# A change to a kernel

A Trainium2 kernel in Tile for eight cores. Each change is traced through the code before it is run; then its result is given, and at the end why.

## The inputs

From the reference program:

~~~python
D_MODEL = 1024
BATCH = 1
SEQ = 512
DEPTH = 2
N_ATT_HEADS = 8
HEAD_DIM = 64
ATT_W = N_ATT_HEADS * HEAD_DIM
N_IDX_HEADS = 4
IDX_DIM = HEAD_DIM
INDEX_TOPK_MAX = 256
Q_BLOCK = 128
D_SSM = D_MODEL
SSM_HEAD_DIM = 64
N_SSM_HEADS = D_SSM // SSM_HEAD_DIM
N_GROUPS = 2
D_STATE = 128
CONV_K = 4
CHUNK = 128
CONV_CH = D_SSM + 2 * N_GROUPS * D_STATE
ROPE_THETA = 10000.0
EPS = 1e-6
NEG = -1e30
IN_SIZES = (ATT_W, HEAD_DIM, HEAD_DIM, ATT_W,
            N_IDX_HEADS * IDX_DIM, IDX_DIM, N_IDX_HEADS,
            D_SSM, CONV_CH, N_SSM_HEADS,
            D_MODEL, D_MODEL)
N_IN = sum(IN_SIZES)
kernel_name = 'hybrid_dsa_ssd_gated_merge_adaln'
_drawn_inputs = setup_float32
def setup_float32(seed: int = 0) -> dict:
    key = jax.random.key(0)
    ks = jax.random.split(key, 16)
    f32 = jnp.float32
    x = jax.random.normal(ks[0], (BATCH, SEQ, D_MODEL), f32)
    c = jax.random.normal(ks[1], (BATCH, D_MODEL), f32)
    w_ada = jax.random.normal(ks[2], (DEPTH, D_MODEL, 3 * D_MODEL), f32) * (0.5 * D_MODEL ** -0.5)
    b_ada = jax.random.normal(ks[3], (DEPTH, 3 * D_MODEL), f32) * 0.02
    norm_g = 1.0 + 0.05 * jax.random.normal(ks[4], (DEPTH, D_MODEL), f32)
    w_in = jax.random.normal(ks[5], (DEPTH, D_MODEL, N_IN), f32) * D_MODEL ** -0.5
    conv_w = jax.random.normal(ks[6], (DEPTH, CONV_K, CONV_CH), f32) * CONV_K ** -0.5
    conv_b = jax.random.normal(ks[7], (DEPTH, CONV_CH), f32) * 0.02
    dt0 = jnp.exp(jax.random.uniform(ks[8], (DEPTH, N_SSM_HEADS), f32, math.log(1e-3), math.log(1e-1)))
    dt_bias = dt0 + jnp.log(-jnp.expm1(-dt0))
    a_log = jnp.log(jax.random.uniform(ks[9], (DEPTH, N_SSM_HEADS), f32, 1.0, 16.0))
    d_skip = 1.0 + 0.1 * jax.random.normal(ks[10], (DEPTH, N_SSM_HEADS), f32)
    ssm_norm_g = 1.0 + 0.05 * jax.random.normal(ks[11], (DEPTH, D_SSM), f32)
    w_branch_a = jax.random.normal(ks[12], (DEPTH, ATT_W, D_MODEL), f32) * ATT_W ** -0.5
    w_branch_s = jax.random.normal(ks[13], (DEPTH, D_SSM, D_MODEL), f32) * D_SSM ** -0.5
    w_out = jax.random.normal(ks[14], (DEPTH, D_MODEL, D_MODEL), f32) * D_MODEL ** -0.5
    final_g = 1.0 + 0.05 * jax.random.normal(ks[15], (D_MODEL,), f32)
    return {'x': x, 'c': c, 'w_ada': w_ada, 'b_ada': b_ada, 'norm_g': norm_g, 'w_in': w_in,
            'conv_w': conv_w, 'conv_b': conv_b, 'dt_bias': dt_bias, 'a_log': a_log, 'd_skip': d_skip,
            'ssm_norm_g': ssm_norm_g, 'w_branch_a': w_branch_a, 'w_branch_s': w_branch_s,
            'w_out': w_out, 'final_g': final_g}
def setup_float32(seed=0):
    import zlib
    import numpy as np
    out = dict(_drawn_inputs(seed))
    spreads = {}
    factors = {'b_ada': 2.943, 'norm_g': 3.164, 'conv_b': 8.0, 'd_skip': 3.542, 'ssm_norm_g': 4.864}
    for name, (base, spread) in spreads.items():
        noise = np.random.default_rng([zlib.crc32(name.encode()), seed]).standard_normal(out[name].shape)
        drawn = base * np.exp(spread * noise) if base else spread * noise
        out[name] = __import__('jax').numpy.asarray(drawn.astype(out[name].dtype))
    for name, factor in factors.items():
        out[name] = (out[name] * factor).astype(out[name].dtype)
    return out
def setup_inputs():
    return {k: jnp.asarray(v).astype(jnp.bfloat16) for k, v in setup_float32(0).items()}
~~~

## The kernel

This version passes the check below.

~~~python
import numpy as np
import ml_dtypes
from concourse import mybir, bass
A = mybir.AluOpType
F = mybir.ActivationFunctionType
AX = mybir.AxisListType
BF = mybir.dt.bfloat16
F32 = mybir.dt.float32
F32R = mybir.dt.float32r
G8 = [list(range(8))]
def input_shard_spec():
    s = ("core_a", "core_b", "hbm")
    return {"x": (None, s, None), "w_ada": (None, None, s)}
def _tables():
    L, hd = 512, 64
    inv = 10000.0 ** (-np.arange(0, hd, 2, dtype=np.float32) / hd)
    ang = np.arange(L, dtype=np.float32)[:, None] * inv.astype(np.float32)[None, :]
    ang = np.concatenate([ang, ang], -1)
    cos, sin = np.cos(ang), np.sin(ang)
    sgn = np.concatenate([-np.ones(32), np.ones(32)]).astype(np.float32)
    rope = np.stack([cos, sin * sgn[None]], 1).astype(np.float32)
    ropeT = np.stack([cos.T, (sin * sgn[None]).T], 1)
    causal = np.where(np.arange(L)[None] <= np.arange(L)[:, None], -1e-30 * np.arange(L)[None], -1e30).astype(np.float32)
    k = np.arange(128)
    c = np.zeros((128, 5, 128), np.float32)
    c[:, 0] = np.eye(128)
    c[:, 1] = k[:, None] > k[None]
    c[:, 2] = k[:, None] <= k[None]
    c[:, 3] = np.where((k[:, None] % 64) == (k[None] % 64), -1e30, 0.0)
    c[:, 4] = np.where(k[:, None] > k[None], -1e30, 0.0)
    return rope, ropeT.astype(np.float32), causal, c
def kernel(tc, ins, outs):
    nc = tc.nc
    V, S, T, P, SY = nc.vector, nc.scalar, nc.tensor, nc.gpsimd, nc.sync
    rope_np, ropeT_np, causal_np, cst_np = _tables()
    rope_d = nc.inline_tensor(rope_np, "rope_tab")
    ropeT_d = nc.inline_tensor(ropeT_np, "ropeT_tab")
    causal_d = nc.inline_tensor(causal_np, "causal_tab")
    cst_d = nc.inline_tensor(cst_np.astype(ml_dtypes.bfloat16), "cst_tab")
    idf_d = nc.inline_tensor(np.eye(128, dtype=np.float32), "idf_tab")
    out = outs[0]
    pid = SY.partition_id()
    grpA = nc.scalar.partition_id() // 4
    w_in, conv_w, conv_b = ins["w_in"], ins["conv_w"], ins["conv_b"]
    from contextlib import ExitStack
    with ExitStack() as es:
        cp = es.enter_context(tc.sbuf_pool(name="const", bufs=1))
        wp = es.enter_context(tc.sbuf_pool(name="w", bufs=1))
        ap = es.enter_context(tc.sbuf_pool(name="act", bufs=1))
        pc = es.enter_context(tc.psum_pool(name="pc", bufs=4))
        pss = es.enter_context(tc.psum_pool(name="ps", bufs=4))
        def cps(name):
            return pc.tile([128, 512], F32, name=name, tag="c")
        def sps(name):
            return pss.tile([128, 512], F32, name=name, tag="s")
        def exchange(stream, *items):
            with tc.collective(replica_groups=G8, shared_outs=[d for d, *_ in items], sems=len(items), stream=stream) as cc:
                for i, (d, s_, kind, pat) in enumerate(items):
                    cc.remote_dma_broadcast_einops(d, s_, remote_sem=cc.sems[i], **{kind: pat})
                for i, (d, *_) in enumerate(items):
                    cc.wait_inc(cc.sems[i], 16, acquire=[d])
        AG = ("repeat", "R p f -> S p R f")
        A2A = ("rearrange", "R p (S f) -> S p R f")
        def load(dst, src, step):
            for k in range(0, dst.shape[1], step):
                SY.dma_start(out=dst[:, k:k + step], in_=src[:, k:k + step])
        def kp(src):
            return src.rearrange("(k p) n -> p k n", p=128)
        stg = cp.tile([72, 128], BF, name="stg")
        stb = cp.tile([48, 128], BF, name="stb")
        brow = cp.tile([1, 2, 3, 128], BF, name="brow")
        cst = cp.tile([128, 5, 128], BF, name="cst")
        SY.dma_start(out=stg[0:8, :], in_=ins["c"].rearrange("o (k p) -> (o k) p", p=128))
        SY.dma_start(out=cst[:, 0], in_=cst_d[:, 0, :])
        wada = [wp.tile([128, 8, 384], BF, name=f"wada{l}", tag="wada", bufs=1) for l in range(2)]
        load(wada[0], kp(ins["w_ada"][0]), 4)
        xr = ap.tile([64, 1024], BF, name="xr", tag="fc", bufs=5)
        S.dma_start(out=xr[:], in_=ins["x"][0])
        identf_t = cp.tile([128, 128], F32, name="identf")
        S.dma_start(out=identf_t[:], in_=idf_d[:, :])
        S.dma_start(out=stg[8:24, :], in_=ins["norm_g"].rearrange("l (k p) -> (l k) p", p=128))
        S.dma_start(out=stg[24:72, :], in_=ins["b_ada"].rearrange("l (k p) -> (l k) p", p=128))
        S.dma_start(out=cst[:, 1:5], in_=cst_d[:, 1:5, :])
        grp = pid // 4
        offs = [pid * 128, 1024 + grp * 128, 1280 + grp * 128]
        hp = cp.tile([128, 3, 2, 2], BF, name="hp")
        rope = cp.tile([64, 2, 64], F32, name="rope")
        causal = cp.tile([128, 256], F32, name="causal")
        ropeT = cp.tile([64, 2, 512], F32, name="ropeT")
        W = [{}, {}]
        def load_loc(l):
            w = W[l]
            wl = kp(w_in[l])
            w["loc"] = wp.tile([128, 8, 468], BF, name="wloc", tag="wloc", bufs=1)
            load(w["loc"][:, :, 0:324], wl[:, :, 1152:1476], 4)
            load(w["loc"][:, :, 324:452], wl[:, :, 512:640], 8)
            load(w["loc"][:, :, 452:468], wl[:, :, 4036:4052], 8)
        def load_bc(l):
            W[l]["bc"] = wp.tile([128, 8, 512], BF, name="wbc", tag="wbc", bufs=1)
            load(W[l]["bc"], kp(w_in[l])[:, :, 3524:4036], 4)
        def load_col(l, a, b):
            if a == 0:
                W[l]["col"] = wp.tile([128, 8, 640], BF, name="wcol", tag="wcol", bufs=1)
            for c0, o, n in [(0, 2500 + pid * 128, 128), (128, 1476 + pid * 128, 128), (256, pid * 64, 64), (320, 640 + pid * 64, 64),
                             (384, 4052 + pid * 128, 128), (512, 5076 + pid * 128, 128)][a:b]:
                load(W[l]["col"][:, :, c0:c0 + n], kp(w_in[l])[:, :, bass.ds(o, n)], 8 if l == 0 else 4)
        def load_out(l, nm):
            src = {"s": "w_branch_s", "a": "w_branch_a", "o": "w_out"}[nm]
            sv = kp(ins[src][l])
            t = wp.tile([128, sv.shape[1], 1024], BF, name="w" + nm, tag="wa" if nm == "a" else "wso", bufs=1)
            W[l][nm] = t
            for k in range(sv.shape[1]):
                for hf in range(2):
                    SY.dma_start(out=t[:, k, hf * 512:hf * 512 + 512], in_=sv[:, k, hf * 512:hf * 512 + 512])
        load_loc(0)
        SY.dma_start(out=rope[:], in_=rope_d[bass.ds(pid * 64, 64), :, :])
        gscr = cp.tile([1, 8], F32, name="gscr")
        gscb = cp.tile([1, 8], BF, name="gscb")
        def gate_on(apx):
            SY.dma_start(out=gscr[0:1, 0:1] if apx.dtype == F32 else gscb[0:1, 0:2], in_=apx)
        identf = identf_t[:]
        identb = cst[:, 0, :]
        u1b, t2b, negdup = cst[:, 1, :], cst[:, 2, :], cst[:, 3, :]
        onesf_t = cp.tile([128, 128], F32, name="onesf")
        P.memset(onesf_t[:], 1.0)
        onesf = onesf_t[:]
        maskz = cp.tile([128, 2, 256], BF, name="maskz")
        P.memset(maskz[:], 0.0)
        onesb = cp.tile([1, 512], BF, name="onesb")
        V.memset(onesb[:], 1.0)
        def trans(dst_ps, src, ident):
            T.transpose(dst_ps, src, ident)
        xT_ps = pc.tile([128, 8, 64], BF, name="xT_ps", tag="c")
        for k in range(8):
            trans(xT_ps[:, k], xr[:, k * 128:(k + 1) * 128], identb[0:64, 0:64])
        xT = ap.tile([128, 8, 64], F32, name="xT", tag="xT", bufs=2)
        V.tensor_copy(xT[:], xT_ps[:])
        sqr = ap.tile([64, 1024], BF, name="sqr", tag="fc", bufs=5)
        ssq0 = cp.tile([64, 1], F32, name="ssq0")
        S.activation(sqr[:], xr[:], F.Square, accum_out=ssq0[:])
        pT = pc.tile([128, 128], BF, name="pT", tag="c")
        trans(pT[:, 0:8], stg[0:8, :], identb[0:8, 0:8])
        cT = cp.tile([128, 8], F32, name="cT")
        V.tensor_copy(cT[:], pT[:, 0:8])
        th = cp.tile([128, 8], F32, name="th")
        S.activation(th[:], cT[:], F.Tanh, scale=0.5)
        sc = cp.tile([128, 8], F32, name="sc")
        V.tensor_scalar(th[:], th[:], 1.0, 0.5, A.add, A.mult)
        V.tensor_tensor(sc[:], th[:], cT[:], A.mult)
        schl = cp.tile([128, 8, 2], BF, name="schl")
        V.tensor_copy(schl[:, :, 0], sc[:])
        V.tensor_tensor(schl[:, :, 1], sc[:], schl[:, :, 0], A.subtract)
        moda = []
        def modulation(l):
            mps = pss.tile([128, 6], F32, name="mps", tag="s")
            for m in range(3):
                for k in range(8):
                    T.matmul(mps[:, m * 2:m * 2 + 2], lhsT=wada[l][:, k, m * 128:(m + 1) * 128], rhs=schl[:, k, :], start=(k == 0), stop=(k == 7))
            modl = cp.tile([128, 3], F32, name=f"modl{l}")
            V.tensor_reduce(modl[:], mps[:].rearrange("p (a b) -> p a b", b=2), axis=AX.X, op=A.add)
            ma = cp.tile([128, 8, 3], F32, name=f"moda{l}")
            exchange("m", (ma[:], modl[:], *AG))
            moda.append(ma)
        modulation(0)
        gate_on(moda[0][0:1, 0, 0:1])
        load_bc(0)
        prT_ps = pc.tile([128, 72], BF, name="prT_ps", tag="c")
        trans(prT_ps[:], stg[:], identb[0:72, 0:72])
        prT = cp.tile([128, 72], F32, name="prT")
        V.tensor_copy(prT[:], prT_ps[:])
        mod = cp.tile([128, 2, 24], F32, name="mod")
        A1 = cp.tile([128, 2, 8], F32, name="A1")
        gate = cp.tile([128, 2, 8], F32, name="gate")
        def mod_finish(l):
            V.tensor_tensor(mod[:, l].rearrange("p (r m) -> p r m", m=3), moda[l][:],
                            prT[:, 24 + 24 * l:48 + 24 * l].rearrange("p (r m) -> p r m", m=3), A.add)
            V.scalar_tensor_tensor(A1[:, l], mod[:, l, 8:16], 1.0, prT[:, 8 + 8 * l:16 + 8 * l], A.add, A.mult)
            V.tensor_scalar(gate[:, l], mod[:, l, 16:24], 0.5, None, A.mult)
        def late_params():
            ps_ = pc.tile([128, 48], BF, name="prB_ps", tag="c")
            trans(ps_[:], stb[:], identb[0:48, 0:48])
            V.tensor_copy(prB[:], ps_[:])
            V.tensor_copy(hpf[:], hp[:])
            S.activation(hpf[:, 1], hpf[:, 1], F.Exp)
            V.tensor_scalar(hpf[:, 1], hpf[:, 1], -1.0, None, A.mult)
            V.tensor_copy(Dc[0:64, :], hpf[0:64, 2, :, 0])
            V.tensor_copy(Dc[64:128, :], hpf[64:128, 2, :, 1])
            V.tensor_scalar(browh[:], brow[:], 0.5, None, A.mult)
        prB = cp.tile([128, 48], F32, name="prB")
        hpf = cp.tile([128, 3, 2, 2], F32, name="hpf")
        Dc = cp.tile([128, 2], F32, name="Dc")
        browh = cp.tile([1, 2, 3, 128], BF, name="browh")
        mhalf = cp.tile([128, 1], F32, name="mhalf")
        V.memset(mhalf[:], -0.5)
        def rs_bcast(ms_of, n, width, name):
            ms = ap.tile([64, width], F32, name=name + "ms", tag="ms")
            V.tensor_scalar(ms[:], ms_of, 1.0 / n, 1e-6, A.mult, A.add)
            rs = ap.tile([64, width], F32, name=name + "rs", tag="rs")
            P.tensor_tensor(rs[:], ms[:], mhalf[0:64, :].to_broadcast([64, width]), A.pow)
            return rs
        def bcast_rows(rs, width, name):
            rb = cps(name + "rb")
            for j in range(width):
                T.matmul(rb[:, j * 64:(j + 1) * 64], lhsT=rs[:, j:j + 1].to_broadcast([64, 128]), rhs=identf[0:64, 0:64], start=True, stop=True)
            return rb
        def colsum(sq, groups, name):
            rd = ap.tile([128, groups, 64], F32, name=name + "rd", tag="rd")
            V.tensor_reduce(rd[:], sq[:].rearrange("p (g k) f -> p g f k", g=groups), axis=AX.X, op=A.add)
            ssp = cps(name + "ss")
            for j in range(groups):
                T.matmul(ssp[0:64, j:j + 1], lhsT=rd[:, j], rhs=onesf[:, 0:1], start=True, stop=True)
            return ssp[0:64, 0:groups]
        def bc(apx):
            return apx.unsqueeze(2).to_broadcast([128, apx.shape[1], 64])
        def xnorm(xT, name):
            sq = ap.tile([128, 8, 64], F32, name="sq", tag="fc", bufs=5)
            S.activation(sq[:], xT[:], F.Square)
            return rs_bcast(colsum(sq, 1, name), 1024, 1, name)
        def split_hl(src, dst):
            V.tensor_copy(dst[:, 0], src)
            V.tensor_tensor(dst[:, 1], src, dst[:, 0], A.subtract)
        def projT(ps_tile, wt, c0, ncol, kk, rhs, np_):
            for c in range(ncol):
                n = 0
                for ps in range(np_):
                    for k in range(kk):
                        T.matmul(ps_tile[:, c * 64:(c + 1) * 64], lhsT=wt[:, k, c0 + c * 128:c0 + (c + 1) * 128], rhs=rhs[:, ps, k], start=(n == 0), stop=(n == np_ * kk - 1))
                        n += 1
        for l in range(2):
            hp_prec = l == 0
            AD = F32 if hp_prec else BF
            SD = F32R if hp_prec else BF
            npass = 2 if hp_prec else 1
            w = W[l]
            rs = rs_bcast(ssq0[:], 1024, 1, "n0") if l == 0 else xnorm(xT, "n1")
            if l == 0:
                rb = bcast_rows(rs, 1, "n0")
                xh = ap.tile([128, 8, 64], F32, name="xh", tag="fc", bufs=5)
                V.tensor_tensor(xh[:], xT[:], rb[:, 0:64].unsqueeze(1).to_broadcast([128, 8, 64]), A.mult)
                mod_finish(0)
            else:
                rb = bcast_rows(rs, 1, "n1")
                xh = ap.tile([128, 8, 64], F32, name="xh", tag="fc", bufs=5)
                V.tensor_tensor(xh[:], xT[:], rb[:, 0:64].unsqueeze(1).to_broadcast([128, 8, 64]), A.mult)
            h = ap.tile([128, 8, 64], F32, name="h", tag="fc", bufs=5)
            hl = ap.tile([128, 2, 8, 64], BF, name="hl", tag="hl")
            for e, a, b in ((V, 0, 4), (P, 4, 6)):
                e.tensor_tensor(h[:, a:b], xh[:, a:b], bc(A1[:, l, a:b]), A.mult)
                e.tensor_tensor(h[:, a:b], h[:, a:b], bc(mod[:, l, a:b]), A.add)
            for k in (6, 7):
                S.activation(h[:, k], xh[:, k], F.Identity, bias=mod[:, l, k:k + 1], scale=A1[:, l, k:k + 1])
            V.tensor_copy(hl[:, 0, 0:4], h[:, 0:4])
            S.activation(hl[:, 0, 4:8], h[:, 4:8], F.Copy)
            V.tensor_tensor(hl[:, 1], h[:], hl[:, 0], A.subtract)
            hall = [ap.tile([128, 8, 8, 64], BF, name=f"hall{i}", tag=f"hall{i}") for i in range(npass)]
            exchange("h", *[(hall[i][:].rearrange("p r k f -> p r (k f)"), hl[:, i].rearrange("p k f -> p (k f)"), *AG) for i in range(npass)])
            if l == 0:
                gate_on(hall[1][0:1, 0, 0, 0:2])
                load_col(0, 0, 2)
                for i in range(3):
                    SY.dma_start(out=stb[24 + i * 8:32 + i * 8, :], in_=conv_w.rearrange("l t c -> (l t) c")[:, bass.ds(offs[i], 128)])
                    SY.dma_start(out=brow[0:1, :, i, :], in_=conv_b[:, bass.ds(offs[i], 128)].unsqueeze(0))
                for i, n in enumerate(("dt_bias", "a_log", "d_skip")):
                    SY.dma_start(out=hp[:, i], in_=ins[n][:, bass.ds(pid * 2, 2)].unsqueeze(0).to_broadcast([128, 2, 2]))
                SY.dma_start(out=stb[0:16, :], in_=ins["ssm_norm_g"].rearrange("l (k p) -> (l k) p", p=128))
                SY.dma_start(out=stb[16:24, :], in_=ins["final_g"].rearrange("(k p) -> k p", p=128))
                for hf in range(2):
                    SY.dma_start(out=causal[hf * 64:hf * 64 + 64, :], in_=causal_d[bass.ds(pid * 64, 64), hf * 256:hf * 256 + 256])
                SY.dma_start(out=ropeT[:], in_=ropeT_d[:, :, :])
                load_col(0, 2, 6)
            loc = cps("loc")
            for ps in range(2):
                for k in range(8):
                    T.matmul(loc[0:64, 0:468], lhsT=hl[:, ps, k], rhs=w["loc"][:, k], start=(ps + k == 0), stop=(ps + k == 8))
            bcp = sps("bcp")
            projT(bcp, w["bc"], 0, 4, 8, hl, npass)
            def rope_rows(dst, src, nh, tag):
                s3 = src.rearrange("p (h d) -> p h d", d=64)
                B = ap.tile([64, nh, 64], F32, name="ropeB", tag=tag)
                V.tensor_tensor(dst, s3, rope[:, 0:1, :].to_broadcast([64, nh, 64]), A.mult)
                V.tensor_tensor(B[:, :, 0:32], s3[:, :, 32:64], rope[:, 1:2, 0:32].to_broadcast([64, nh, 32]), A.mult)
                V.tensor_tensor(B[:, :, 32:64], s3[:, :, 0:32], rope[:, 1:2, 32:64].to_broadcast([64, nh, 32]), A.mult)
                V.tensor_tensor(dst, dst, B[:], A.add)
            qk = ap.tile([64, 6, 64], F32, name="qk", tag="qk")
            rope_rows(qk[:, 0:5], loc[0:64, 0:320], 5, "ropeB5")
            V.tensor_copy(qk[:, 5], qk[:, 4])
            wi = ap.tile([128, 4], F32, name="wi", tag="wi")
            dtl = ap.tile([128, 16], F32, name="dtl", tag="dtl")
            for hf in range(2):
                V.tensor_scalar(wi[hf * 64:hf * 64 + 64], loc[0:64, 320:324], 0.0625, None, A.mult)
                V.tensor_copy(dtl[hf * 64:hf * 64 + 64], loc[0:64, 452:468])
            tp = cps("tp")
            trans(tp[:, 0:64], qk[:, 4:6].rearrange("p a b -> p (a b)"), identf[0:64, 0:64])
            trans(tp[:, 64:128], qk[:, 0:2].rearrange("p a b -> p (a b)"), identf[0:64, 0:64])
            trans(tp[:, 128:192], qk[:, 2:4].rearrange("p a b -> p (a b)"), identf[0:64, 0:64])
            kiT = ap.tile([128, 64], F32, name="kiT", tag="kiT")
            V.tensor_copy(kiT[:], tp[:, 0:64])
            qiT = ap.tile([128, 2, 64], F32, name="qiT", tag="qiT")
            V.tensor_copy(qiT[:].rearrange("p a b -> p (a b)"), tp[:, 64:192])
            kia = ap.tile([128, 8, 64], F32, name="kia", tag="kia")
            dta = ap.tile([128, 8, 2], F32, name="dta", tag="dta")
            exchange("ki", (kia[:], kiT[:], *AG), (dta[:], dtl[:], *A2A))
            kr = ap.tile([64, 2, 64], F32, name="kr", tag="kr")
            rope_rows(kr[:, 0:1], loc[0:64, 324:388], 1, "ropeB1")
            V.tensor_copy(kr[:, 1], kr[:, 0])
            vd = ap.tile([128, 64], AD, name="vd", tag="vd")
            for hf in range(2):
                V.tensor_copy(vd[hf * 64:hf * 64 + 64, :], loc[0:64, 388:452])
            idl = identf if hp_prec else identb
            kvp = pss.tile([128, 64], F32, name="kvp", tag="s")
            trans(kvp[:], kr[:].rearrange("p a b -> p (a b)"), identf[0:64, 0:64])
            khl = ap.tile([128, 2, 64], BF, name="khl", tag="khl")
            split_hl(kvp[:], khl[:])
            kall = [ap.tile([128, 8, 64], BF, name=f"kall{i}", tag=f"kall{i}") for i in range(npass)]
            va = ap.tile([128, 8, 64], AD, name="va", tag="va")
            exchange("kv", *[(kall[i][:], khl[:, i], *AG) for i in range(npass)], (va[:], vd[:], *AG))
            bcl = ap.tile([128, 256], AD, name="bcl", tag="bcl")
            S.activation(bcl[:], bcp[:, 0:256], F.Copy)
            bca = ap.tile([128, 8, 256], AD, name="bca", tag="big")
            exchange("bc", (bca[:], bcl[:], *AG))
            if l == 0:
                late_params()
                gate_on(kall[0][0:1, 0, 0:2])
                load(wada[1], kp(ins["w_ada"][1]), 2)
                load_out(0, "s")
                load_out(0, "a")
            vv = ap.tile([128, 4, 64], AD, name="vv", tag="vv")
            for hf in range(2):
                P.tensor_copy(vv[hf * 64:hf * 64 + 64], va[hf * 64:hf * 64 + 64].rearrange("p (t e) f -> p t e f", e=2)[:, :, hf])
            def cstart(i, name):
                pp = sps(name)
                for k in range(8):
                    T.matmul(pp[:], lhsT=w["col"][:, k, i * 128:(i + 1) * 128], rhs=hall[0][:, :, k, :], start=(k == 0), stop=(k == 7 and npass == 1))
                return pp
            def cend(pp, i):
                if npass == 2:
                    for k in range(8):
                        T.matmul(pp[:], lhsT=w["col"][:, k, i * 128:(i + 1) * 128], rhs=hall[1][:, :, k, :], start=False, stop=(k == 7))
            def cproj(i, name):
                pp = cstart(i, name)
                cend(pp, i)
                return pp
            def conv(i, src, odt):
                xp = ap.tile([128, 515], SD, name=f"xp{i}", tag="xp", bufs=2)
                P.memset(xp[:, 0:3].bitcast(F32) if hp_prec else xp[:, 0:3], 0.0)
                S.activation(xp[:, 3:515] if i == 0 else xp[:, 3:515].rearrange("p (r f) -> p r f", f=64), src, F.Copy)
                dg = ap.tile([128, 4, 128], SD, name="dg", tag="dg", bufs=2)
                col = 24 + i * 8 + l * 4
                for t in range(4):
                    P.tensor_scalar(dg[:, t], identf, prB[:, col + t:col + t + 1], 0.5, A.mult, A.mult)
                cv = sps(f"cv{i}")
                for t in range(4):
                    T.matmul(cv[:], lhsT=dg[:, t], rhs=xp[:, t:t + 512], start=(t == 0), stop=False)
                T.matmul(cv[:], lhsT=browh[0:1, l, i], rhs=onesb[0:1, :], start=False, stop=True)
                tt = ap.tile([128, 512], F32, name="tt", tag="fs", bufs=4)
                S.activation(tt[:], cv[:], F.Tanh)
                o = ap.tile([128, 512], odt, name=f"cvo{i}", tag=f"cvo{i}")
                V.scalar_tensor_tensor(o[:], tt[:], 1.0, cv[:], A.add, A.mult)
                return o
            xsp = cstart(0, "xsp")
            zp = cstart(1, "zp")
            dots = [cps(f"dot{b}") for b in range(2)]
            for j in range(2):
                for b in range(2):
                    for hf in range(2):
                        T.matmul(dots[b][hf * 64:hf * 64 + 64, j * 256:j * 256 + 256], lhsT=qiT[b * 64:b * 64 + 64, j, :],
                                 rhs=kia[b * 64:b * 64 + 64, hf * 4:hf * 4 + 4].rearrange("p r f -> p (r f)"), start=True, stop=True)
            rl = []
            for b in range(2):
                r = ap.tile([128, 2, 256], F32, name="relu", tag="relu", bufs=2)
                S.activation(r[:].rearrange("p j f -> p (j f)"), dots[b][:], F.Relu)
                rl.append(r)
            score = None
            for hh in range(4):
                ns = ap.tile([128, 256], F32, name="score", tag="score", bufs=2)
                V.scalar_tensor_tensor(ns[:], rl[hh % 2][:, hh // 2], wi[:, hh:hh + 1], causal[:] if score is None else score[:], A.mult, A.add)
                score = ns
            ml = ap.tile([128, 128], F32, name="ml", tag="ml")
            cur = score
            for i in range(16):
                V.max(ml[:, i * 8:i * 8 + 8], cur[:])
                if i < 15:
                    nx = ap.tile([128, 256], F32, name="work", tag="work", bufs=2)
                    V.match_replace(nx[:], ml[:, i * 8:i * 8 + 8], cur[:], -3e38)
                    cur = nx
            mlB = ap.tile([64, 128], F32, name="mlB", tag="mlB")
            V.tensor_copy(mlB[:], ml[64:128, ::-1])
            V.tensor_tensor(mlB[:], mlB[:], ml[0:64, :], A.max)
            Tm = ap.tile([64, 1], F32, name="Tm", tag="Tm")
            V.tensor_reduce(Tm[:], mlB[:], axis=AX.X, op=A.min)
            Td = ap.tile([128, 1], F32, name="Td", tag="Td")
            for hf in range(2):
                V.tensor_scalar(Td[hf * 64:hf * 64 + 64], Tm[:], -1e29, None, A.max)
            for hf in range(2):
                V.tensor_scalar(maskz[hf * 64:hf * 64 + 64, hf], score[hf * 64:hf * 64 + 64], Td[hf * 64:hf * 64 + 64], None, A.is_lt)
            dx = ap.tile([128, 4, 2], F32, name="dx", tag="dx")
            for hf in range(2):
                hs = slice(hf * 64, hf * 64 + 64)
                V.tensor_tensor(dx[hs], dta[hs].rearrange("p (c e) h -> p c e h", e=2)[:, :, hf], hpf[hs, 0, l].unsqueeze(1).to_broadcast([64, 4, 2]), A.add)
            da = ap.tile([128, 4, 2], F32, name="da", tag="da")
            S.activation(da[:], dx[:], F.Abs)
            S.activation(da[:], da[:], F.Exp, scale=-1.0)
            S.activation(da[:], da[:], F.Ln, bias=1.0)
            dt = ap.tile([128, 4, 2], F32, name="dt", tag="dt")
            V.scalar_tensor_tensor(dt[:], dx[:], 0.0, da[:], A.max, A.add)
            adt = ap.tile([128, 4, 2], F32, name="adt", tag="adt")
            V.tensor_tensor(adt[:], dt[:], hpf[:, 1, l].unsqueeze(1).to_broadcast([128, 4, 2]), A.mult)
            ahl = ap.tile([128, 2, 4, 2], BF, name="ahl", tag="ahl")
            split_hl(adt[:], ahl[:])
            nap = cps("nap")
            for i in range(2):
                T.matmul(nap[:, 0:8], lhsT=t2b, rhs=ahl[:, i].rearrange("p c h -> p (c h)"), start=(i == 0), stop=(i == 1))
            nacs = ap.tile([128, 4, 2], F32, name="nacs", tag="nacs")
            V.tensor_scalar(nacs[:].rearrange("p c h -> p (c h)"), nap[:, 0:8], -1.0, None, A.mult)
            E = []
            for hh in range(2):
                sg = cps("sg")
                e = ap.tile([128, 4, 128], F32, name="E", tag="ex", bufs=4)
                for c in range(4):
                    sl = slice(c * 128, c * 128 + 128)
                    for i in range(2):
                        T.matmul(sg[:, sl], lhsT=ahl[:, i, c, hh:hh + 1].to_broadcast([128, 128]), rhs=t2b, start=(i == 0), stop=False)
                    T.matmul(sg[:, sl], lhsT=identb, rhs=cst[:, 4, :], start=False, stop=True)
                    S.activation(e[:, c], sg[:, sl], F.Exp, bias=nacs[:, c, hh:hh + 1])
                E.append(e)
            ac = cps("ac")
            for hh in range(2):
                for c in range(4):
                    for i in range(2):
                        T.matmul(ac[hh * 64:hh * 64 + 64, c * 128:c * 128 + 128], lhsT=ahl[:, i, c, hh:hh + 1].to_broadcast([128, 64]), rhs=t2b, start=(i == 0), stop=(i == 1))
            X = ap.tile([128, 512], F32, name="X", tag="ex", bufs=4)
            S.activation(X[:], ac[:], F.Exp)
            cdp = cps("cdp")
            T.matmul(cdp[:, 0:8], lhsT=onesf, rhs=adt[:].rearrange("p c h -> p (c h)"), start=True, stop=True)
            cd = ap.tile([128, 4, 2], F32, name="cd", tag="cd")
            S.activation(cd[:].rearrange("p c h -> p (c h)"), cdp[:, 0:8], F.Exp)
            cend(xsp, 0)
            xs = conv(0, xsp[:], F32)
            Bt = conv(1, bca[:, :, bass.ds(grpA * 64, 64)], SD)
            Ct = conv(2, bca[:, :, bass.ds(grpA * 64 + 128, 64)], SD)
            cend(zp, 1)
            tt = ap.tile([128, 512], F32, name="tt", tag="fs", bufs=4)
            S.activation(tt[:], zp[:], F.Tanh, scale=0.5)
            zc = ap.tile([128, 512], F32, name="zc", tag="fs", bufs=4)
            S.activation(zc[:], zp[:], F.Copy)
            sz = ap.tile([128, 512], F32, name="sz", tag="sz")
            P.tensor_tensor(sz[:], tt[:], zc[:], A.mult)
            P.tensor_tensor(sz[:], sz[:], zc[:], A.add)
            cb = sps("cb")
            for c in range(4):
                sl = slice(c * 128, c * 128 + 128)
                T.matmul(cb[:, sl], lhsT=Bt[:, sl], rhs=Ct[:, sl], start=True, stop=True)
            cbs = ap.tile([128, 512], F32, name="cbs", tag="fs", bufs=4)
            S.activation(cbs[:], cb[:], F.Copy)
            M = []
            for hh in range(2):
                m = ap.tile([128, 4, 128], SD, name="M", tag="mr", bufs=4)
                (V, P)[hh].tensor_tensor(m[:].rearrange("p c l -> p (c l)"), (cb, cbs)[hh][:], E[hh][:].rearrange("p c l -> p (c l)"), A.mult)
                M.append(m)
            xtp = sps("xtp")
            for c in range(4):
                trans(xtp[:, c * 128:c * 128 + 128], xs[:, c * 128:c * 128 + 128], identf)
            xdz = ap.tile([128, 4, 2, 128], SD, name="xdz", tag="xdz")
            P.memset(xdz[:].bitcast(F32) if hp_prec else xdz[:], 0.0)
            xd2 = ap.tile([128, 4, 128], BF, name="xd2", tag="xd2")
            x4 = xtp[:].rearrange("p (c h d) -> p c h d", c=4, h=2)
            for hh in range(2):
                xv = xdz[:, :, hh, hh * 64:hh * 64 + 64]
                V.tensor_tensor(xv, x4[:, :, hh], dt[:, :, hh:hh + 1].to_broadcast([128, 4, 64]), A.mult)
                V.tensor_tensor(xd2[:, :, hh * 64:hh * 64 + 64], xv, E[hh][:, :, 127:128].to_broadcast([128, 4, 64]), A.mult)
            BtR = Bt
            btp = pss.tile([128, 512], F32 if hp_prec else BF, name="btp", tag="s")
            for c in range(3):
                if hp_prec:
                    trans(btp[:, c * 128:c * 128 + 128], Bt[:, c * 128:c * 128 + 128].bitcast(F32), identf)
                else:
                    trans(btp[:, c * 128:c * 128 + 128], Bt[:, c * 128:c * 128 + 128], identb)
            bk = ap.tile([128, 3, 128], BF, name="bk", tag="bk")
            S.activation(bk[:].rearrange("p c n -> p (c n)"), btp[:, 0:384], F.Copy)
            stp = sps("stp")
            for c in range(3):
                T.matmul(stp[:, c * 128:c * 128 + 128], lhsT=bk[:, c], rhs=xd2[:, c], start=True, stop=True)
            pv = None
            prev = []
            for c in range(3):
                pn = ap.tile([128, 128], SD, name="pv", tag="pv", bufs=3)
                for hh in range(2):
                    hs = slice(hh * 64, hh * 64 + 64)
                    if pv is None:
                        V.tensor_copy(pn[:, hs], stp[:, c * 128 + hh * 64:c * 128 + hh * 64 + 64])
                    else:
                        V.scalar_tensor_tensor(pn[:, hs], pv[:, hs], cd[:, c, hh:hh + 1], stp[:, c * 128 + hh * 64:c * 128 + hh * 64 + 64], A.mult, A.add)
                pv = pn
                prev.append(pn)
            yo = sps("yo")
            for c in range(3):
                sl = slice(c * 128 + 128, c * 128 + 256)
                T.matmul(yo[:, sl], lhsT=prev[c][:], rhs=Ct[:, sl], start=True, stop=True)
            yp = sps("yp")
            for c in range(4):
                sl = slice(c * 128, c * 128 + 128)
                for hh in range(2):
                    T.matmul(yp[:, sl], lhsT=xdz[:, c, hh], rhs=M[hh][:, c], start=(hh == 0), stop=(hh == 1))
            y1 = ap.tile([128, 512], F32, name="y1", tag="fs", bufs=4)
            V.scalar_tensor_tensor(y1[:], xs[:], Dc[:, l:l + 1], yp[:], A.mult, A.add)
            yx = ap.tile([128, 384], F32, name="yx", tag="fs", bufs=4)
            V.tensor_tensor(yx[:], X[:, 128:512], yo[:, 128:512], A.mult)
            V.tensor_tensor(y1[:, 128:512], y1[:, 128:512], yx[:], A.add)
            y2 = ap.tile([128, 512], F32, name="y2", tag="y2")
            V.scalar_tensor_tensor(y2[:], y1[:], 0.5, sz[:], A.mult, A.mult)
            yg = ap.tile([128, 8, 64], F32, name="yg", tag="yg")
            exchange("y", (yg[:], y2[:], *A2A))
            qp = cproj(2, "qp")
            qs = ap.tile([128, 512], BF, name="qs", tag="qs")
            rot = ap.tile([64, 512], F32, name="rot", tag="fs", bufs=4)
            for hf in range(2):
                S.activation(rot[hf * 32:hf * 32 + 32, :], qp[32 - hf * 32:64 - hf * 32, :], F.Copy)
            q1 = ap.tile([64, 512], F32, name="q1", tag="fs", bufs=4)
            V.tensor_tensor(q1[:], qp[0:64, :], ropeT[:, 0, :], A.mult)
            P.tensor_tensor(rot[:], rot[:], ropeT[:, 1, :], A.mult)
            P.tensor_tensor(q1[:], q1[:], rot[:], A.add)
            S.activation(qs[0:64, :], q1[:], F.Copy)
            V.tensor_tensor(qs[64:128, :], q1[:], qs[0:64, :], A.subtract)
            tga = ap.tile([64, 512], F32, name="tga", tag="fs", bufs=4)
            S.activation(tga[:], qp[64:128, :], F.Tanh, scale=0.5)
            gsr = ap.tile([64, 512], AD, name="gsr", tag="mr", bufs=4)
            V.scalar_tensor_tensor(gsr[:], tga[:], 1.0, qp[64:128, :], A.add, A.mult)
            qall = ap.tile([128, 8, 64], BF, name="qall", tag="qall")
            gar = ap.tile([64, 8, 64], AD, name="gar", tag="gar")
            exchange("q", (qall[:], qs[:], *A2A), (gar[:], gsr[:], *A2A))
            sga = ap.tile([128, 4, 64], AD, name="sga", tag="sga")
            for hf in range(2):
                P.tensor_copy(sga[hf * 64:hf * 64 + 64], gar[:].rearrange("p (k e) f -> p k e f", e=2)[:, :, hf])
            glt = []
            for i in range(2):
                gp = cproj(3 + i, f"gp{i}")
                tg = ap.tile([128, 512], AD, name=f"tg{i}", tag="mr", bufs=4)
                S.activation(tg[:], gp[:], F.Tanh, scale=0.5)
                glt.append(tg)
            gts = ap.tile([128, 2, 8, 64], AD, name="gts", tag="big")
            exchange("g", *[(gts[:, i], glt[i][:], *A2A) for i in range(2)])
            if l == 0:
                modulation(1)
                mod_finish(1)
                load_loc(1)
                load_bc(1)
                load_col(1, 0, 6)
                load_out(0, "o")
                for nm in "sao":
                    load_out(1, nm)
            pr = []
            for g in range(4):
                lg = cps(f"lg{g}")
                for i in range(npass):
                    T.matmul(lg[:], lhsT=qall[:, 2 * g:2 * g + 2, :].rearrange("p a b -> p (a b)"), rhs=kall[i][:].rearrange("p r f -> p (r f)"), start=(i == 0), stop=False)
                T.matmul(lg[:], lhsT=negdup, rhs=maskz[:].rearrange("p a b -> p (a b)"), start=False, stop=True)
                mx = ap.tile([128, 1], F32, name="mx", tag="mx", bufs=2)
                V.reduce_max(mx[:], lg[:], axis=AX.X)
                V.tensor_scalar(mx[:], mx[:], -0.125, None, A.mult)
                p = ap.tile([128, 512], AD, name="p", tag="ex", bufs=4)
                sm = ap.tile([128, 1], F32, name="sm", tag="sm", bufs=2)
                S.activation(p[:], lg[:], F.Exp, bias=mx[:], scale=0.125, accum_out=sm[:])
                rc = ap.tile([128, 1], F32, name="rc", tag="rc", bufs=2)
                V.reciprocal(rc[:], sm[:])
                V.tensor_scalar(p[:], p[:], rc[:], None, A.mult)
                pr.append(p)
            ysq = ap.tile([128, 8, 64], F32, name="ysq", tag="fs", bufs=4)
            S.activation(ysq[:], yg[:], F.Square)
            yb = bcast_rows(rs_bcast(colsum(ysq, 2, f"y{l}"), 512, 2, f"y{l}"), 2, f"y{l}")
            yn = ap.tile([128, 8, 64], F32, name="yn", tag="fs", bufs=4)
            V.tensor_tensor(yn[:], yg[:], bc(prB[:, 8 * l:8 + 8 * l]), A.mult)
            for g in range(2):
                V.tensor_tensor(yn[:, g * 4:g * 4 + 4], yn[:, g * 4:g * 4 + 4], yb[:, g * 64:g * 64 + 64].unsqueeze(1).to_broadcast([128, 4, 64]), A.mult)
            ynhl = ap.tile([128, 2, 8, 64], BF, name="ynhl", tag="ynhl")
            split_hl(yn[:], ynhl[:])
            ysp = sps("ysp")
            projT(ysp, w["s"], 0, 8, 8, ynhl, npass)
            m2 = ap.tile([128, 512], F32, name="m2", tag="y2")
            V.scalar_tensor_tensor(m2[:], gts[:, 1].rearrange("p k f -> p (k f)"), 1.0, ysp[:], A.add, A.mult)
            op = pss.tile([128, 256], F32, name="op", tag="s")
            pts = []
            for t in range(4):
                ptp = pc.tile([128, 512], AD, name="ptp", tag="c")
                for g in range(4):
                    trans(ptp[:, g * 128:(g + 1) * 128], pr[g][:, t * 128:(t + 1) * 128], idl)
                pt = ap.tile([128, 512], AD, name="pt", tag="mr", bufs=4)
                if t % 2:
                    S.activation(pt[:], ptp[:], F.Copy)
                else:
                    V.tensor_copy(pt[:], ptp[:])
                pts.append(pt)
            for e in range(2):
                for t in range(4):
                    T.matmul(op[e * 64:e * 64 + 64, :], lhsT=vv[:, t], rhs=pts[t][:].rearrange("p (g e f) -> p g e f", g=4, e=2)[:, :, e, :], start=(t == 0), stop=(t == 3))
            og = ap.tile([128, 4, 64], F32, name="og", tag="og")
            V.scalar_tensor_tensor(og[:].rearrange("p j f -> p (j f)"), op[:], 0.5, sga[:].rearrange("p j f -> p (j f)"), A.mult, A.mult)
            oghl = ap.tile([128, 2, 4, 64], BF, name="oghl", tag="oghl")
            split_hl(og[:], oghl[:])
            yap = cps("yap")
            projT(yap, w["a"], 0, 8, 4, oghl, npass)
            mg = ap.tile([128, 8, 64], F32, name="mg", tag="fc", bufs=5)
            mgf = mg[:].rearrange("p k f -> p (k f)")
            V.scalar_tensor_tensor(mgf, gts[:, 0].rearrange("p k f -> p (k f)"), 1.0, yap[:], A.add, A.mult)
            V.tensor_tensor(mgf, mgf, m2[:], A.add)
            mghl = ap.tile([128, 2, 8, 64], BF, name="mghl", tag="mghl")
            split_hl(mg[:], mghl[:])
            xop = cps("xop")
            projT(xop, w["o"], 0, 8, 8, mghl, npass)
            xt = ap.tile([128, 8, 64], F32, name="xt", tag="fc", bufs=5)
            V.tensor_tensor(xt[:], xop[:].rearrange("p (k f) -> p k f", k=8), bc(gate[:, l]), A.mult)
            xn = ap.tile([128, 8, 64], F32, name="xT", tag="xT", bufs=2)
            V.tensor_tensor(xn[:], xt[:], xT[:], A.add)
            xT = xn
        rsf = xnorm(xT, "fin")
        fh = ap.tile([128, 8, 64], F32, name="fh", tag="fc", bufs=5)
        V.tensor_tensor(fh[:], xT[:], bc(prB[:, 16:24]), A.mult)
        orow = ap.tile([64, 1024], BF, name="orow", tag="relu", bufs=2)
        for half in range(2):
            fp = cps("fp")
            for k in range(4):
                trans(fp[0:64, k * 128:(k + 1) * 128], fh[:, half * 4 + k], identf)
            if half:
                S.activation(orow[:, half * 512:(half + 1) * 512], fp[0:64, :], F.Copy, scale=rsf[:])
            else:
                V.tensor_scalar(orow[:, half * 512:(half + 1) * 512], fp[0:64, :], rsf[:], None, A.mult)
        oall = ap.tile([64, 8, 1024], BF, name="oall", tag="hall0")
        exchange("h", (oall[:], orow[:], *AG))
        SY.dma_start(out=out[0].rearrange("(r p) f -> p r f", p=64), in_=oall[:])
~~~

## The check

Each version is built for the chip and then run in the instruction-level simulator with its race detector on. The run must end, and the outputs must be finite and agree with the reference within bounds. A version can fail by a data race, a semaphore race, a deadlock, NaN or inf, wrong values, a read of memory that it has not written, or a refusal by the build. The simulator fills memory that was never written with NaN and refuses most reads of bytes that still belong to an earlier tile. Tile gives a tile its slot at its first write; tiles of one tag take their slots in the order in which the code first writes them, while other ready work may be reordered; a deadlock over slots is found when the kernel is built. The race detector takes semaphore waits and drains, with what follows from them, as order. Queue order serves between TensorE's matmuls and transposes, except in the row-tile case below; on another engine it does not order a compute instruction's write after an earlier compute instruction's read, whatever the distance. It also counts as data races, when nothing orders them, two engines on one PSUM bank and 32-partition quadrant, reads included; two matmuls from different row tiles of one tiling mode into one bank and quadrant; and two Pool instructions in which different Q7 cores both read or both write the same 16 partitions, the cores being counted from each operand's start partition. A wait on an engine's compute instruction covers its earlier compute instructions. Most reads of SBUF or PSUM bytes last written under another tensor's name are refused, padding included.

## Change 1, to the kernel above

~~~diff
--- before.py
+++ after.py
@@ -49,6 +49,7 @@
         ap = es.enter_context(tc.sbuf_pool(name="act", bufs=1))
         pc = es.enter_context(tc.psum_pool(name="pc", bufs=4))
         pss = es.enter_context(tc.psum_pool(name="ps", bufs=4))
+        es.enter_context(tc.manual_schedule(engines={mybir.EngineType.SP}))
         def cps(name):
             return pc.tile([128, 512], F32, name=name, tag="c")
         def sps(name):
@@ -104,6 +105,10 @@
             for c0, o, n in [(0, 2500 + pid * 128, 128), (128, 1476 + pid * 128, 128), (256, pid * 64, 64), (320, 640 + pid * 64, 64),
                              (384, 4052 + pid * 128, 128), (512, 5076 + pid * 128, 128)][a:b]:
                 load(W[l]["col"][:, :, c0:c0 + n], kp(w_in[l])[:, :, bass.ds(o, n)], 8 if l == 0 else 4)
+        gscr = cp.tile([1, 8], F32, name="gscr")
+        gscb = cp.tile([1, 8], BF, name="gscb")
+        def gate_on(apx):
+            SY.dma_start(out=gscr[0:1, 0:1] if apx.dtype == F32 else gscb[0:1, 0:2], in_=apx)
         def load_out(l, nm):
             src = {"s": "w_branch_s", "a": "w_branch_a", "o": "w_out"}[nm]
             sv = kp(ins[src][l])
@@ -112,12 +117,10 @@
             for k in range(sv.shape[1]):
                 for hf in range(2):
                     SY.dma_start(out=t[:, k, hf * 512:hf * 512 + 512], in_=sv[:, k, hf * 512:hf * 512 + 512])
+                if k % 2 == 1:
+                    gate_on(t[0:1, k - 1, 0:2])
         load_loc(0)
         SY.dma_start(out=rope[:], in_=rope_d[bass.ds(pid * 64, 64), :, :])
-        gscr = cp.tile([1, 8], F32, name="gscr")
-        gscb = cp.tile([1, 8], BF, name="gscb")
-        def gate_on(apx):
-            SY.dma_start(out=gscr[0:1, 0:1] if apx.dtype == F32 else gscb[0:1, 0:2], in_=apx)
         identf = identf_t[:]
         identb = cst[:, 0, :]
         u1b, t2b, negdup = cst[:, 1, :], cst[:, 2, :], cst[:, 3, :]
@@ -294,33 +297,37 @@
             trans(tp[:, 64:128], qk[:, 0:2].rearrange("p a b -> p (a b)"), identf[0:64, 0:64])
             trans(tp[:, 128:192], qk[:, 2:4].rearrange("p a b -> p (a b)"), identf[0:64, 0:64])
             kiT = ap.tile([128, 64], F32, name="kiT", tag="kiT")
-            V.tensor_copy(kiT[:], tp[:, 0:64])
+            ki_ins = V.tensor_copy(kiT[:], tp[:, 0:64])
             qiT = ap.tile([128, 2, 64], F32, name="qiT", tag="qiT")
             V.tensor_copy(qiT[:].rearrange("p a b -> p (a b)"), tp[:, 64:192])
             kia = ap.tile([128, 8, 64], F32, name="kia", tag="kia")
             dta = ap.tile([128, 8, 2], F32, name="dta", tag="dta")
-            exchange("ki", (kia[:], kiT[:], *AG), (dta[:], dtl[:], *A2A))
             kr = ap.tile([64, 2, 64], F32, name="kr", tag="kr")
             rope_rows(kr[:, 0:1], loc[0:64, 324:388], 1, "ropeB1")
             V.tensor_copy(kr[:, 1], kr[:, 0])
-            vd = ap.tile([128, 64], AD, name="vd", tag="vd")
+            kvs = ap.tile([128, 2, 128] if hp_prec else [128, 2, 64], BF, name="kvs", tag="kvs")
+            kvf = kvs[:].rearrange("p a b -> p (a b)")
+            vd = kvf[:, 128:256].bitcast(F32) if hp_prec else kvf[:, 64:128]
             for hf in range(2):
                 V.tensor_copy(vd[hf * 64:hf * 64 + 64, :], loc[0:64, 388:452])
             idl = identf if hp_prec else identb
-            kvp = pss.tile([128, 64], F32, name="kvp", tag="s")
-            trans(kvp[:], kr[:].rearrange("p a b -> p (a b)"), identf[0:64, 0:64])
-            khl = ap.tile([128, 2, 64], BF, name="khl", tag="khl")
-            split_hl(kvp[:], khl[:])
-            kall = [ap.tile([128, 8, 64], BF, name=f"kall{i}", tag=f"kall{i}") for i in range(npass)]
-            va = ap.tile([128, 8, 64], AD, name="va", tag="va")
-            exchange("kv", *[(kall[i][:], khl[:, i], *AG) for i in range(npass)], (va[:], vd[:], *AG))
+            kvp = cps("kvp")[:, 0:64]
+            trans(kvp, kr[:].rearrange("p a b -> p (a b)"), identf[0:64, 0:64])
+            V.tensor_copy(kvf[:, 0:64], kvp)
+            if hp_prec:
+                V.tensor_tensor(kvf[:, 64:128], kvp, kvf[:, 0:64], A.subtract)
+            nkv = 256 if hp_prec else 128
+            kva = ap.tile([128, 8, nkv], BF, name="kva", tag="kva")
+            kall = [kva[:, :, i * 64:i * 64 + 64] for i in range(npass)]
+            va = kva[:, :, 128:256].bitcast(F32) if hp_prec else kva[:, :, 64:128]
             bcl = ap.tile([128, 256], AD, name="bcl", tag="bcl")
             S.activation(bcl[:], bcp[:, 0:256], F.Copy)
             bca = ap.tile([128, 8, 256], AD, name="bca", tag="big")
-            exchange("bc", (bca[:], bcl[:], *AG))
+            exchange("ki", (kia[:], kiT[:], *AG), (dta[:], dtl[:], *A2A), (kva[:], kvf, *AG), (bca[:], bcl[:], *AG))
             if l == 0:
-                late_params()
-                gate_on(kall[0][0:1, 0, 0:2])
+                with tc.issue_after(ki_ins.ins):
+                    late_params()
+                gate_on(kva[0:1, 0, 0:2])
                 load(wada[1], kp(ins["w_ada"][1]), 2)
                 load_out(0, "s")
                 load_out(0, "a")
@@ -516,11 +523,12 @@
             for hf in range(2):
                 S.activation(rot[hf * 32:hf * 32 + 32, :], qp[32 - hf * 32:64 - hf * 32, :], F.Copy)
             q1 = ap.tile([64, 512], F32, name="q1", tag="fs", bufs=4)
-            V.tensor_tensor(q1[:], qp[0:64, :], ropeT[:, 0, :], A.mult)
+            S.activation(q1[:], qp[0:64, :], F.Copy)
             P.tensor_tensor(rot[:], rot[:], ropeT[:, 1, :], A.mult)
+            P.tensor_tensor(q1[:], q1[:], ropeT[:, 0, :], A.mult)
             P.tensor_tensor(q1[:], q1[:], rot[:], A.add)
             S.activation(qs[0:64, :], q1[:], F.Copy)
-            V.tensor_tensor(qs[64:128, :], q1[:], qs[0:64, :], A.subtract)
+            P.tensor_tensor(qs[64:128, :], q1[:], qs[0:64, :], A.subtract)
             tga = ap.tile([64, 512], F32, name="tga", tag="fs", bufs=4)
             S.activation(tga[:], qp[64:128, :], F.Tanh, scale=0.5)
             gsr = ap.tile([64, 512], AD, name="gsr", tag="mr", bufs=4)
@@ -552,7 +560,7 @@
             for g in range(4):
                 lg = cps(f"lg{g}")
                 for i in range(npass):
-                    T.matmul(lg[:], lhsT=qall[:, 2 * g:2 * g + 2, :].rearrange("p a b -> p (a b)"), rhs=kall[i][:].rearrange("p r f -> p (r f)"), start=(i == 0), stop=False)
+                    T.matmul(lg[:], lhsT=qall[:, 2 * g:2 * g + 2, :].rearrange("p a b -> p (a b)"), rhs=kall[i], start=(i == 0), stop=False)
                 T.matmul(lg[:], lhsT=negdup, rhs=maskz[:].rearrange("p a b -> p (a b)"), start=False, stop=True)
                 mx = ap.tile([128, 1], F32, name="mx", tag="mx", bufs=2)
                 V.reduce_max(mx[:], lg[:], axis=AX.X)
~~~

### Trace

1. The hunks in diff order.
 - `tc.manual_schedule(engines={SP})`: SP instructions keep the order in which the code writes them.
 - `gscr`, `gscb` and `gate_on` move above `load_out`.
 - `load_out` gains `gate_on(t[0:1, k - 1, 0:2])` for odd k.
 - `ki_ins` names the copy into `kiT`. The `ki` exchange moves down.
 - `vd`, `khl` become views of `kvs`. `kall[i]`, `va` become views of `kva`. `kvp` moves from PSUM tag "s" to "c".
 - Three exchanges become one with four items and four semaphores.
 - `late_params()` sits inside `tc.issue_after(ki_ins.ins)`, and the gate reads `kva`.
 - `q1` starts as a ScalarE copy; the multiply and the low-part subtract move to Pool.
 - The `lg` matmul takes `rhs=kall[i]`.

2. SP order, layer 0: can an SP instruction wait on one behind it?
 - `gate_on(moda[0]...)` waits for exchange "m". That needs `wada[0]` and `stg[0:8]`, both loaded earlier.
 - `load_bc(0)` follows. `gate_on(hall[1]...)` needs `hl`, which comes from `xr`, `A1` and `mod`; their loads are ahead on SP or on the scalar queue.
 - Next come `load_col(0,0,2)`, the parameter loads, `causal`, `ropeT` and `load_col(0,2,6)`.
 - `gate_on(kva...)` needs `loc` (`wloc`, `rope`), `bcp` (`wbc`) and `hl`, all loaded ahead of it. No cycle here.
 - `wada[1]` reuses the single `wada` slot, whose last reader is `modulation(0)`, already implied by the first gate.

3. SP order, weight slots. "wso" has one slot and four users: s0, o0, s1, o1.
 - The second load block, after exchange "g", is `load_loc(1)`, `load_bc(1)`, `load_col(1, 0, 6)`, `load_out(0, "o")`, then s, a, o of layer 1.
 - `load_col(1)` waits for `cproj(4)` of layer 0, which needs `wcol` and `hall`; their loads are ahead on SP or on the scalar queue.
 - o0 waits for `projT(ysp, w["s"], ...)`, whose inputs are `yg` and s0, both ahead.
 - s1 waits for the layer-0 `xop`, which needs o0, just ahead.
 - a1 waits for layer-0 `yap`, which is earlier than `xop`.
 - o1 waits for layer-1 `ysp`, which needs s1, `wloc`, `wbc` and `wcol` of layer 1: all ahead.
 - Only the final store is behind o1. Slot order and SP order agree.

4. Could layer-1 exchanges be SP instructions and sit behind o1? The body of `tc.collective`, and the engine on which `remote_dma_broadcast_einops` and `wait_inc` run, are left out. If they were SP instructions, layer-1 exchange "h" would stand behind `load_out(1, "o")`, which waits on layer-1 work: a deadlock. No printed line puts them on SP; this stays a residual risk, not a finding.

5. Gates inside `load_out`. For "s" and "o", k runs 0..7 and gates fall at 1, 3, 5, 7; for "a", at 1 and 3.
 - At k=1 the gate reads `t[0:1, 0, 0:2]`, written by the k=0, hf=0 DMA just issued under the same tile. The source is BF, so the target is `gscb[0:1, 0:2]`: two elements into two.
 - Successive gates overwrite `gscb`. The Trainium skill says two DMAs on one queue are not ordered without the completion semaphore; Tile derives the write-after-write and read-after-write waits from its access history.
 - The last gate reads `t[0:1, 6]`. `gate_on` is bound before any `load_out` call. Closed.

6. `kvs` in layer 0: [128,2,128] BF, flattened to 256 elements, 512 B.
 - `kvf[:, 128:256].bitcast(F32)` is 64 fp32 starting at byte 256, aligned. Both hf copies fill all 128 partitions.
 - `kvf[:, 0:64]` receives the high part and `kvf[:, 64:128]` the low part. All 256 elements are written before the exchange.
 - Layer 1: [128,2,64] gives 128 elements. 0:64 is K, 64:128 is `vd` as BF. All are written; the old tail is not read.
 - The subtract has one PSUM input (`kvp`) and one SBUF input, legal for VectorE.

7. `kva` in layer 0 is [128,8,256] BF.
 - `kall[0]` is 0:64, `kall[1]` is 64:128, and `va` is 128:256 as fp32, row step 128 fp32. These match the packing in step 6.
 - Layer 1: nkv=128, `kall[0]` is 0:64 and `va` is 64:128, also matching.
 - Space: out go `khl` 256 B, `vd` 256 B, `kall0`/`kall1` 2048 B and `va` 2048 B, in all 4608 B. In come `kvs` 512 B and `kva` 4096 B, also 4608 B.

8. Does sending fp32 halves as BF do harm? A low half-word of an fp32 V value can carry an exponent of all ones, which read as bf16 looks like NaN or inf. The exchange names BF at both ends, so nothing casts; the bytes pass unchanged. The only arithmetic reader is `P.tensor_copy(vv...)` through the fp32 view. `kall[i]` never covers 128:256, and the gate reads columns 0:2. A check that inspected DMA data by dtype would trip, but no printed line describes one. Small residual risk.

9. The merged exchange. It waits for `kiT`, `dtl`, `kvf`, `bcl` and the four destinations on every core.
 - `bca` in layer 0 takes the first "big" slot. In layer 1 it waits for layer-0 `gts`, last read by `m2` and `mg`, both before layer 1's `xT`.
 - `gts` in layer 0 waits for `conv(1)` and `conv(2)`, which depend only on this exchange.
 - `kva` in layer 1 waits for layer-0 `lg` and `vv`. No source depends on another item's arrival.
 - Each item has its own `cc.sems[i]`, waited at 16 as before, so no increments mix.

10. PSUM tag "c", four slots. The order is now `rb`, `loc`, `tp`, `kvp`, `prB_ps`, `dot0`, `dot1`.
 - `prB_ps` needs `rb`'s slot, released after `xh`. `dot0` needs a free slot, such as `loc`'s, whose last reads feed `vd`, `kr`, `wi` and `dtl`, none of which wait on `dots`.
 - `prB_ps` needs all 48 rows of `stb`: 0:16, 16:24, 24:48 are loaded, and those DMAs precede the `kva` gate on SP.
 - The edges from `issue_after` run from the late VectorE instructions back to the earlier `kiT` copy, which does not read their results. No cycle.

11. Pool `q1` chain. `S.activation(q1[:], qp[0:64, :], F.Copy)` reads PSUM, so Pool touches only SBUF. `rot` is still first written before `q1` in tag "fs". The product and sum run on partitions 0–63 with cores 0–3, with Tile's dependencies between them. Values are the same fp32.

12. `P.tensor_tensor(qs[64:128, :], q1[:], qs[0:64, :], A.subtract)` reads partitions 0–63 and writes 64–127 with cores 0–3. Could an earlier Pool write to 64–127 by cores 4–7 be unordered, such as `sz`? The subtract waits on ScalarE's `qs[0:64]`, which waits on Pool's `q1` sum; that wait covers earlier Pool work. The 128-partition Pool writes of the next layer that rest on its `xT`, such as `h` and `sz`, follow through exchange "q" and later consumers. `sga` hf=1 also runs with cores 0–3 at 64–127, and it waits on exchange "q". The reads use cores 0–3 on 0–63 throughout. Likely closed.

13. `rhs=kall[i]` has free dims 8 by 64, 512 columns into one 2 KiB bank. The same form, a three-dimensional rhs into `pp[:]`, is `rhs=hall[0][:, :, k, :]`. Key order r then f is unchanged.

14. Weighing. No certain fault was found. The residual risks are an SP-side exchange behind `load_out(1, "o")` (step 4), then the widening bitcast views (step 8). The riskiest new access, the Pool write of `qs[64:128]`, closes through `S.activation(qs[0:64, :], q1[:], F.Copy)`. The forecast is a pass.

Verdict before the run: it passes the check (chance of passing: 72 in 100).

### Result

The version produced NaN or inf.

~~~text
concourse.bass_interp.WorkerFailure: Worker process crashed during simulation: 1 (exit code 1), 2 (exit code 1), 3 (exit code 1), 4 (exit code 1), 5 (exit code 1), 6 (exit code 1), 7 (exit code 1), 8 (exit code 1)
Worker 1 raised bass_rust.NonfiniteError: kvs_391 has 26 nan elements, 0.079345703125%
(The other workers' errors are in this exception's `raised`, and on stderr.)
~~~

## Trying a fix

Step 8 found this fault. The message's `kvs_391` is layer 0's BF `kvs`: 26 of 128 × 256 = 32768 elements is 0.0793 percent. Low half-words of fp32 `vd`, read as bf16 by the merged exchange, likely are the NaNs. An fp32 container keeps both kinds of content finite.

~~~diff
--- before.py
+++ after.py
@@ -306,7 +306,7 @@
             rope_rows(kr[:, 0:1], loc[0:64, 324:388], 1, "ropeB1")
             V.tensor_copy(kr[:, 1], kr[:, 0])
-            kvs = ap.tile([128, 2, 128] if hp_prec else [128, 2, 64], BF, name="kvs", tag="kvs")
-            kvf = kvs[:].rearrange("p a b -> p (a b)")
-            vd = kvf[:, 128:256].bitcast(F32) if hp_prec else kvf[:, 64:128]
+            kvs = ap.tile([128, 128], AD, name="kvs", tag="kvs")
+            kvf = kvs[:].bitcast(BF) if hp_prec else kvs[:]
+            vd = kvs[:, 64:128]
             for hf in range(2):
                 V.tensor_copy(vd[hf * 64:hf * 64 + 64, :], loc[0:64, 388:452])
@@ -317,16 +317,16 @@
             if hp_prec:
                 V.tensor_tensor(kvf[:, 64:128], kvp, kvf[:, 0:64], A.subtract)
-            nkv = 256 if hp_prec else 128
-            kva = ap.tile([128, 8, nkv], BF, name="kva", tag="kva")
-            kall = [kva[:, :, i * 64:i * 64 + 64] for i in range(npass)]
-            va = kva[:, :, 128:256].bitcast(F32) if hp_prec else kva[:, :, 64:128]
+            kva = ap.tile([128, 8, 128], AD, name="kva", tag="kva")
+            kvb = kva[:].bitcast(BF) if hp_prec else kva[:]
+            kall = [kvb[:, :, i * 64:i * 64 + 64] for i in range(npass)]
+            va = kva[:, :, 64:128]
             bcl = ap.tile([128, 256], AD, name="bcl", tag="bcl")
             S.activation(bcl[:], bcp[:, 0:256], F.Copy)
             bca = ap.tile([128, 8, 256], AD, name="bca", tag="big")
-            exchange("ki", (kia[:], kiT[:], *AG), (dta[:], dtl[:], *A2A), (kva[:], kvf, *AG), (bca[:], bcl[:], *AG))
+            exchange("ki", (kia[:], kiT[:], *AG), (dta[:], dtl[:], *A2A), (kva[:], kvs[:], *AG), (bca[:], bcl[:], *AG))
             if l == 0:
                 with tc.issue_after(ki_ins.ins):
                     late_params()
-                gate_on(kva[0:1, 0, 0:2])
+                gate_on(kva[0:1, 0, 0:1])
                 load(wada[1], kp(ins["w_ada"][1]), 2)
                 load_out(0, "s")
~~~

In layer 0, V travels as fp32, and a pair of finite bf16 K parts read as fp32 takes its exponent from a finite half, so neither is NaN. Space stays 512 B for `kvs` and 4096 B for `kva`; the gate copies one fp32 into `gscr`. New risks are the narrowing `bitcast(BF)` views and a fault later in the run that the NaN hid, such as a race in the merged exchange or the Pool `qs` chain. A pass is likelier than not. Chance of passing: 77 in 100.

The patched version passed the check.

The run confirms that with `kvs` and `kva` declared `AD` and sent as such, neither the NaN nor any hidden fault stops the check; the patched version was not run on a chip. The patch only quiets the check: the same bytes move. It adds no order and keeps the four-item exchange. `kva` was mended in the same way, but no run tested that hunk alone. That the exchange was the flagging reader stays a guess.

## Why change 1 failed

The deciding rule comes from the message: contents are tested for finiteness as elements of the dtype they are declared or read in, here bf16. The tile and its view in the exchange were both BF, and both became fp32, so the runs do not tell the two apart. Before the change `vd` and `va` were `AD` tiles of their own, so fp32 V was never tested as bf16.

On a chip only the checker objects: both ends of the exchange are BF, the Trainium skill has a DMA cast only where dtypes differ, and `vv` is copied from the fp32 view.

The trace in hindsight. Step 8 had the mechanism: "A low half-word of an fp32 V value can carry an exponent of all ones". It set this aside with "no printed line describes one", although the check lists "NaN or inf" among the ways to fail without limiting it to outputs. It assumed that only arithmetic readers matter. With 4096 low halves, each stored twice, and odds of about 1 in 256 for each, a bad pattern was all but certain. That count, from the shape and `bitcast(F32)`, was never made, so "Small residual risk" was wrong.

Step 14 ranked this below the SP risk of step 4. By default `cc.wait_inc` only declares a coming count; it executes nothing and holds no engine, so no wait of that kind stands on SP. The issuer of the sends is not printed, but the patched version keeps that SP order and passed.

Step 9 says the two convs "depend only on this exchange". They also need `prB` and `browh` from `late_params()`. No cycle follows.

The byte sums of step 7 recount correctly, and they hold for the patched version too.

To carry over. When fp32 data is packed into a bf16-declared tile through a bitcast, count the low half-words that would read as NaN or inf: this simulator can test them as bf16. Declaring the tile fp32, sending it as fp32 and viewing the finite bf16 part through the bitcast avoids it.
